# A change to a kernel

A Trainium2 kernel in raw Bass. Each change is traced through the code before it is run; then its result is given, and at the end why.

## The inputs

From the reference program:

~~~python
D_MODEL = 1024
BATCH = 1
SEQ = 512
DEPTH = 4
DEC_BATCH = 8
DEC_SEQ = 1
PAST_LEN = 256
PAGE_SIZE = 128
N_MIXERS = 3
POOL_WINDOWS = (2, 4, 8, 16)
N_POOL_GROUPS = len(POOL_WINDOWS)
POOL_GROUP = D_MODEL // N_POOL_GROUPS
POOL_HIST = max(POOL_WINDOWS) - 1
CONV_WIDTH = 31
CONV_HIST = CONV_WIDTH - 1
N_HEADS = 8
HEAD_DIM = D_MODEL // N_HEADS
QK_DIM = HEAD_DIM // 2
D_FF = -(-8 * D_MODEL // (3 * 256)) * 256
QBLOCK = 128
NORM_EPS = 1e-6
MASK_VALUE = -1e30
N_POOL_LAYERS = len(range(0, DEPTH, N_MIXERS))
N_CONV_LAYERS = len(range(1, DEPTH, N_MIXERS))
N_ATTN_LAYERS = len(range(2, DEPTH, N_MIXERS))
kernel_name = "pool_conv_diffattn_hybrid_step"
~~~

The reference program's inputs, by name, type and shape:

~~~text
x_prompt: float32 [1, 512, 1024]
x_sample: float32 [8, 1, 1024]
state_pool: float32 [2, 8, 15, 1024]
state_conv: float32 [1, 8, 30, 1024]
cache_k: float32 [1, 20, 128, 8, 2, 64]
cache_v: float32 [1, 20, 128, 8, 128]
page_table: int32 [8, 2]
norm_mix: float32 [4, 1024]
norm_ffn: float32 [4, 1024]
pool_w: float32 [2, 4, 256, 256]
pool_scale: float32 [2, 1024]
conv_w_in: float32 [1, 1024, 2048]
conv_b_in: float32 [1, 2048]
conv_dw: float32 [1, 31, 1024]
conv_dw_b: float32 [1, 1024]
conv_ln_g: float32 [1, 1024]
conv_ln_b: float32 [1, 1024]
conv_w_out: float32 [1, 1024, 1024]
conv_b_out: float32 [1, 1024]
attn_w_qkv: float32 [1, 1024, 3072]
attn_q_norm: float32 [1, 64]
attn_k_norm: float32 [1, 64]
attn_lq1: float32 [1, 64]
attn_lk1: float32 [1, 64]
attn_lq2: float32 [1, 64]
attn_lk2: float32 [1, 64]
attn_subln: float32 [1, 128]
attn_w_o: float32 [1, 1024, 1024]
ffn_w_gate: float32 [4, 1024, 2816]
ffn_w_up: float32 [4, 1024, 2816]
ffn_w_down: float32 [4, 2816, 1024]
~~~

## The kernel

This version passes the check below. Parts that the changes do not touch are left out, as marked.

~~~python
import math
from contextlib import ExitStack
import numpy as np
import concourse.bass as bass
from concourse import mybir
F32 = mybir.dt.float32
F32R = mybir.dt.float32r
I32 = mybir.dt.int32
ALU = mybir.AluOpType
ACT = mybir.ActivationFunctionType
AX = mybir.AxisListType
P = 128
# ... lines 13 to 15 left out
T = SEQ + DEC
HALF = T // 2
# ... lines 18 to 29 left out
PLAIN = 3
PAIRS_OF = (range(0, FH - PLAIN), range(FH - PLAIN, 2 * FH - PLAIN))
PAIRS = 2 * FH - PLAIN
LOADS, DOWN, DOWN_M = [], [], []
_u, _m = 2 * PLAIN, 2 * PLAIN
# ... lines 35 to 44 left out
ORDER = [("pool0", 2, 8), ("ffn0", FFN_UNITS, FFN_TILES), ("conv_in", 16, 16), ("conv_out", 8, 8),
         ("ffn1", FFN_UNITS, FFN_TILES), ("qkv", 24, 24), ("w_o", 8, 8),
         ("ffn2", FFN_UNITS, FFN_TILES), ("pool1", 2, 8), ("ffn3", FFN_UNITS, FFN_TILES)]
# ... lines 48 to 83 left out
    for layer in range(4):
# ... lines 85 to 98 left out
MIX = {"pool0": 0, "conv": 9, "attn": 17, "pool1": 26}
# ... lines 100 to 107 left out
STORED = {"pool0": 2, "conv": 4, "attn": 4 + 2 * HEADS, "pool1": 6 + 2 * HEADS, "end": 4 + 2 * HEADS + 2 * KT}
# ... lines 109 to 135 left out
def trunk_step(nc, x_prompt, x_sample, state_pool, state_conv, cache_k, cache_v, page_table,
# ... lines 137 to 143 left out
    with ctx:
# ... lines 145 to 192 left out
        xn0 = take("xn0", [P, KT, HALF])
        xn0_hi = take("xn0_hi", [P, KT, HALF], F32R)
        xt_at = take.end
        xt = take("xt", [P, 3, 4, HALF])
# ... lines 197 to 204 left out
        xn1 = take("xn1", [P, KT, HALF])
        xt3 = take("xt3", [P, 4, HALF])
# ... lines 207 to 254 left out
        conv = take("conv", [P, KT, T])
# ... lines 256 to 353 left out
        stored, moved, last_stored = sem("stored"), sem("moved"), sem("last_stored")
# ... lines 355 to 384 left out
        w_summed, x_scaled, x_summed = sem("w_summed"), sem("x_scaled"), sem("x_summed")
        xs_hi_ok, xs_lo_ok = sem("xs_hi_ok"), sem("xs_lo_ok")
        begun_ok, joined = sem("begun_ok"), sem("joined")
        XS = ((xn0, xn0_hi, xn0_lo, slice(0, 4)), (xn0, xn0_hi, xn0_lo, slice(4, 8)), (xt, xt_hi, xt_lo, 1),
              (xt, xt_hi, xt_lo, 0), (xt, xt_hi, xt_lo, 2))
        XS = [(own[:, k], hi[:, k], lo[:, k]) for own, hi, lo, k in XS]
        XS += [(xn1[:, 4:8], late_hi[:, 1], late_lo[:, 1]), (xt3[:], late_hi[:, 0], late_lo[:, 0])]
# ... lines 392 to 411 left out
        TP = {"start": 0, "conv": 12, "pool1": 18, "end": 34}
        @block.sync
        def _(sp):
# ... lines 415 to 425 left out
            def load_ffn(layer):
# ... lines 427 to 433 left out
                for l, (kind, n, g) in enumerate(LOADS):
# ... lines 435 to 440 left out
                    if kind == "pair":
                        src = gate_up(g, PLAIN + n)
                    elif n < 2 * PLAIN:
# ... lines 444 to 461 left out
            def shifted(j):
# ... lines 463 to 466 left out
                for f in range(16 if j < 3 else BY_SP):
                    to, src = shift(j, f)
                    sp.dma_start(to, src).then_inc(glu_in[j % 2], 16)
# ... lines 470 to 536 left out
            sp.wait_ge(stored, 16 * STORED["end"])
        @block.tensor
        def _(pe):
# ... lines 540 to 573 left out
            def batch(b, parts, dst=None):
                if b >= 2:
                    pe.wait_ge(tp_taken, b - 1)
                to = bank[b % 2]
                for cols, src in parts:
                    rows_n, cols_n = src.shape[0], src.shape[-1]
                    last = pe.transpose(to[0:cols_n, cols:cols + rows_n], src, ident[0:rows_n, 0:rows_n])
# ... lines 581 to 677 left out
            def keep_warm(to, src):
                pe.matmul(to, ident, src, start=True, stop=True)
# ... lines 680 to 684 left out
            def start_tile(n, k, to, taken):
                if taken:
                    pe.wait_ge(tp_taken, taken)
                for b in range(4):
                    pe.wait_ge(rows_in[b], 16)
                    last = pe.transpose(to[:, b * P:(b + 1) * P], x_rows[:, b, k * P:(k + 1) * P], ident)
# ... lines 691 to 697 left out
            def ffn(layer):
                u, m0, r = UNIT[f"ffn{layer}"], TILE[f"ffn{layer}"], 2 * layer + 1
                first_unit(At(u), At(m0), r, XIN[r])
                for j in range(1, 2 * PLAIN):
# ... lines 702 to 713 left out
                def seven_blocks(j, tiles_done):
                    J = PAIRS * layer + j
                    if j >= 2:
                        pe.wait_ge(h_ready, FT * layer + PLAIN + j - 1)
# ... lines 718 to 754 left out
            def turn_tile(layer, m0, m):
                pe.wait_ge(evacuated, m0 + DOWN_M[1] + m + 1)
                src, tb = (x[:, m, :], TP["pool1"] + 2 * m) if layer == 2 else (x_out[:, m % 4, :], TP["end"] + 2 * m)
# ... lines 758 to 763 left out
            def stacked(j, to):
# ... lines 765 to 768 left out
                for r in range(ROUNDS):
                    rows = P if r < ROUNDS - 1 else 32 * (SHIFTS - 1)
                    for c in range(4):
                        last = pe.matmul(to[32 * c:32 * c + 32, :], diag_z[j % 3][0:rows, r, c, :],
                                         glu_z[j % 2][0:rows, c, SHIFTS * r:SHIFTS * r + SEQ], start=r == 0, stop=r == ROUNDS - 1)
                last.then_inc(tile_stacked, 1)
            def conv_mixer():
                u, m0 = UNIT["conv_in"], TILE["conv_in"]
                for i in range(KT):
                    for half in range(2):
# ... lines 779 to 783 left out
                        if n == 12:
                            pe.wait_ge(tp_taken, TP["conv"] + 4)
# ... lines 786 to 788 left out
                    if i in (1, 2):
                        pe.wait_ge(hist_in, 48)
                        for b in range(2 * i - 2, 2 * i):
                            batch(TP["conv"] + b, [(240 * k + 120 * t, chist_rows[:, t, (2 * b + k) * P:(2 * b + k + 1) * P])
# ... lines 793 to 797 left out
                for b in range(2):
                    tails(TP["conv"] + 4 + b, glu, SEQ, TAIL_C, b)
# ... lines 800 to 802 left out
                sources = [conv[:, 4, :], conv[:, 5, :], conv[:, 2, :], sq[:, 1, :], conv[:, 6, :]]
                last_tile = conv[:, KT - 1, :]
# ... lines 805 to 846 left out
                for k in range(KT + 2):
                    for i, t in ((0, k), (1, k - 2)):
                        if 0 <= t < KT:
                            if i == 0:
                                pe.wait_ge(mix_hi_ok, MIX["conv"] + t + 1)
# ... lines 852 to 855 left out
                                pe.wait_ge(mix_lo_ok, MIX["conv"] + t + 1)
# ... lines 857 to 865 left out
            def attention():
# ... lines 867 to 920 left out
                def turn_back(h):
                    pe.wait_ge(o_scaled, h + 1)
                    if h >= 3:
                        pe.wait_ge(mix_lo_ok, MIX["attn"] + h - 2)
# ... lines 925 to 961 left out
                pe.wait_ge(tp_taken, TP["conv"] + 6)
# ... lines 963 to 1053 left out
                def half_unit(i, h):
                    n, m = At(UNIT["w_o"] + i), At(TILE["w_o"] + i)
                    for k in range(KT):
# ... lines 1057 to 1059 left out
                        if (i, h) == (0, 0) and k >= 6:
                            pe.wait_ge(mix_lo_ok, MIX["attn"] + k + 1)
# ... lines 1062 to 1064 left out
                pe.wait_ge(mix_lo_ok, MIX["attn"] + 6)
                for i in range(2):
                    half_unit(i, 0)
                pe.wait_ge(mix_lo_ok, MIX["attn"] + 1 + HEADS)
# ... lines 1069 to 1090 left out
        def _(act):
# ... lines 1092 to 1167 left out
                high(1)
                if q == 0:
                    split(At(0))
                    take_tile(6, 4, bank6[:])
                act.wait_ge(smp_ready, q + 1)
                act.activation(mix_hi[:, :, SEQ:T], smp_diff[:], ACT.Copy).then_inc(mix_hi_ok, 1)
                high(2)
                high(3)
                if q == 0:
                    split(At(1))
                next_tile(0)
                next_tile(1)
                high(4)
                high(5)
                if q == 0:
                    take_tile(7, 5, bank7[:])
                next_tile(2)
                next_tile(3)
                high(6)
                high(7)
                if q == 0:
                    take_tile(8, 6, bank6[:])
                    take_tile(9, 7, bank7[:])
                    take_batch(10, vec[:, P:2 * P], bank6[:, 0:P])
                    take_batch(11, vec[:, 2 * P:379], bank7[:, 0:123])
                next_tile(4)
                next_tile(5)
                high_next(6)
                high_next(7)
                squares(r, At(6), 6)
                split(At(u + 3))
                squares(r, At(7), 7)
            def take_tile(n, k, src):
                take_batch(n, x[:, k, 0:SEQ], src)
            def ffn(layer):
                u, m0, r = UNIT[f"ffn{layer}"], TILE[f"ffn{layer}"], 2 * layer + 1
                token_scale(r)
                if layer == 0:
                    act.wait_ge(lam_sums, 2)
                    act.activation(lam_tmp[:, QK:QK + 2], lam_tmp[:, QK:QK + 2], ACT.Exp).then_inc(lam_exps, 1)
                if layer == 2:
                    act.wait_ge(stored, 16 * STORED["attn"])
                if layer % 3 == 0:
                    act.wait_ge(state_ready, 2 * (layer // 3) + 2)
                def x_high(b):
                    act.wait_ge(x_scaled, layer + 1)
                    if X_SUMMED[b]:
                        act.wait_ge(x_summed, 4 * layer + X_SUMMED[b])
                    own, hi, _ = XS[b]
                    act.activation(hi, own, ACT.Copy).then_inc(xs_hi_ok, 1)
                def high(j, b):
                    q, J = raw_of_pair(layer, j), PAIRS * layer + j
                    if b < 2:
                        act.wait_ge(landed[q.slot(4)], (q.turn(4).v + 1) * 16)
                    elif b == 6:
                        act.wait_ge(landed[(q + 1).slot(4)], ((q + 1).turn(4).v + 1) * 16)
                    else:
                        act.wait_ge(w_summed, 4 * J + (3, 1, 2, 4)[b - 2])
                    act.activation(block_w(j, b)[0], block_of(b, q), ACT.Copy).then_inc(blk_hi, 1)
                def h_high(f):
                    act.wait_ge(h_ready, FT * layer + f + 1)
                    act.activation(h_hi[:, f % FH, :], h2[:], ACT.Copy).then_inc(h_hi_ok, 1)
                for c in range(PLAIN):
                    n, f = At(u + 2 * c), FT * layer + c
                    if c + 1 < PLAIN:
                        split(n + 2)
                    else:
                        for b in range(3):
                            high(0, b)
                    act.wait_ge(evacuated, m0 + 2 * c + 1)
                    act.activation(silu2[:], gate_n[:], ACT.Silu).then_inc(sg_ready, 1)
                    if c + 1 < PLAIN:
                        split(n + 3)
                    else:
                        for b in (3, 4):
                            high(0, b)
                        x_high(4)
                        act.wait_ge(units_done, u + 2 * PLAIN)
                        for b in (5, 6):
                            x_high(b)
# ... lines 1248 to 1254 stand in the diff
                    for b in range(7):
                        if b == 3:
                            act.wait_ge(joined, 4 * J + 1)
                            act.activation(silu2[:, 0:HALF], silu2[:, 0:HALF], ACT.Silu)
                        if b == 6:
                            act.wait_ge(joined, 4 * J + 4)
                            act.activation(silu2[:, HALF:T], silu2[:, HALF:T], ACT.Silu).then_inc(sg_ready, 1)
                        act.wait_ge(blk_done, 7 * J + b + 1)
                        if b in (0, 2, 4):
                            if J:
                                act.wait_ge(joined, 4 * J - 3 + b // 2)
                            if j == 0 and b == 0:
                                act.wait_ge(sg_ready, FT * layer + PLAIN)
                            act.activation(begun[b // 2][:], pair[:, J % 2, 0:HALF], ACT.Copy).then_inc(begun_ok, 1)
                        if b == (0 if j else 2) and j != PAIRS_OF[1][0]:
                            h_high(f - 1)
                        ahead(b)
                    if last:
                        h_high(f)
                gain = {0: V_MIX + 8, 1: V_MIX + 16, 2: None, 3: None}[layer]
                def down_first():
                    for c in range(KT):
                        n = At(u + DOWN[0] + 2 * c)
                        if c + 1 < KT:
                            split(n + 2, 768)
                            split(n + 3, 640)
                        else:
                            j = PAIRS_OF[1][0]
                            for b in range(3):
                                high(j, b)
                            act.wait_ge(units_done, n.start + 1)
                            for b in (3, 4):
                                high(j, b)
                            act.wait_ge(units_done, n.start + 2)
                            for b in (5, 6):
                                high(j, b)
                def down(i):
                    for c in range(4):
                        n, m = at(u + DOWN[1] + 2 * c, 8, i), at(c, 4, i)
                        last = i != 0 and c == 3 if layer >= 2 else False
                        if n.i is not None or n.start + 2 < UNITS:
                            split(n + 2, 1024 if layer < 2 and c == 3 or last else 768)
                        if layer >= 2 and i + c:
                            take_turned(layer, m.start - 1)
                        if layer == 2 and m.start == KT - 1:
                            updated(r + 1, m0 + DOWN_M[1], m, c, gain)
                        if n.i is not None or n.start + 3 < UNITS:
                            split(n + 3, 1024 if layer < 2 and c == 3 or last else 640)
                        if layer < 2 or layer == 2 and m.start < KT - 1:
                            updated(r + 1, m0 + DOWN_M[1], m, c, gain)
                for half in range(2):
                    for j in PAIRS_OF[half]:
                        last = j == PAIRS_OF[half][-1]
                        def ahead(b):
                            if not last:
                                high(j + 1, b)
                            elif b in (4, 6):
                                split(At(u + DOWN[half] + b // 2 - 2), (768, 640)[b // 2 - 2])
                        join(j, ahead, last)
                    if half == 0:
                        down_first()
                    elif layer < 2:
                        with act.Fori(0, 2) as i:
                            down(i)
                    else:
                        if layer == 2:
                            act.wait_ge(h_lo_ok, 3 * FT)
                        for i in range(2):
                            down(i)
                        if layer == 3:
                            take_turned(layer, KT - 1)
            def take_turned(layer, m):
                tb = TP["pool1" if layer == 2 else "end"] + 2 * m
                cols = slice(m * P, (m + 1) * P)
                if layer == 2:
                    take_batch(tb, x_turned[:, :, cols], bank6[:, :].rearrange("p (b c) -> p b c", b=4))
                    take_batch(tb + 1, xs_l[:, cols], bank7[0:DEC, 0:P])
                else:
                    take_batch(tb, y_sb[:, m, 0:SEQ], bank6[:, :])
                    take_batch(tb + 1, y_sb[0:DEC, m, SEQ:SEQ + P], bank7[0:DEC, 0:P])
            def conv_mixer():
# ... lines 1336 to 1339 left out
                def products(f0, f1):
                    for f in range(f0, min(f1, TAPS * len(POOL_TILES))):
                        t, w = divmod(f, TAPS)
                        i = POOL_TILES[t]
                        if w == 0:
                            act.wait_ge(glu_ready, i + 1)
                            act.activation(conv[:, i, 0:SEQ], glu[:, i, 0:SEQ], ACT.Identity, scale=tap(0, i),
# ... lines 1347 to 1352 left out
                def take_sum(j, summed):
                    k = PE_TILES[j]
                    act.wait_ge(tile_stacked, j + 1)
                    act.activation(conv[:, k, 0:SEQ], summed[:], ACT.Identity,
                                   bias=vec[:, V_DWB + k:V_DWB + k + 1]).then_inc(conv_pe_ready, 1)
                for i in range(KT):
# ... lines 1359 to 1372 left out
                    if i in (1, 2):
                        for b in range(2 * i - 2, 2 * i):
                            take_batch(TP["conv"] + b, hist_c[:, 2 * b:2 * b + 2, :, 0:HIST_C],
# ... lines 1376 to 1379 left out
                for f in range(BY_SP, 16):
                    to, src = shift(3, f)
                    act.dma_start(to, src).then_inc(glu_in_act, 16)
                act.wait_ge(stored, 16 * STORED["pool0"])
                for b in range(2):
                    take_batch(TP["conv"] + 4 + b, stage[0:TAIL_C, 512 * b:512 * b + 512], bank[b % 2][0:TAIL_C, :])
                take_sum(2, pair[:, 0, :])
                take_sum(3, acc[:, 2, :])
                for k in range(KT):
                    act.wait_ge(cent, k + 1)
                    act.activation(glu[:, k, 0:T], conv[:, k, :], ACT.Square).then_inc(csq, 1)
# ... lines 1391 to 1393 left out
                for k in range(KT):
                    act.wait_ge(cnorm, k + 1)
                    act.activation(conv[:, k, :], glu[:, k, 0:T], ACT.Silu, scale=vec[:, V_LNG + k:V_LNG + k + 1],
                                   bias=vec[:, V_LNB + k:V_LNB + k + 1]).then_inc(cact, 1)
                    act.wait_ge(cact, k + 1)
                    act.activation(mix_hi[:, k, :], conv[:, k, :], ACT.Copy).then_inc(mix_hi_ok, 1)
# ... lines 1400 to 1402 left out
            def attention():
# ... lines 1404 to 1440 left out
                for h in range(HEADS + 2):
# ... lines 1442 to 1445 left out
                    if 1 <= h <= HEADS:
# ... lines 1447 to 1449 left out
                        for j, to in enumerate((k_tok, v_tok)):
                            act.activation(to[:, g % 2], pair[:, j, :].rearrange("p (b c) -> p b c", b=4), ACT.Copy).then_inc(t_taken, 1)
# ... lines 1452 to 1540 left out
        def _(dve):
# ... lines 1542 to 1546 left out
            def split(n, cols=1024):
# ... lines 1548 to 1550 left out
                dve.tensor_tensor(w_lo[n.slot(2)][:, 0:cols], raw[:, raw_of(n).slot(4), 0:cols],
                                  w_hi[n.slot(2)][:, 0:cols].bitcast(F32), ALU.subtract).then_inc(split_lo, 1)
# ... lines 1553 to 1555 left out
            def next_low(xi, m, gain):
                dve.wait_ge(xin_hi_ok, m.v + (8 * xi + 1))
                g = vec[:, gain + m.start:gain + m.start + 1] if m.i is None else vec[:, bass.ds((m + gain).v, 1)]
                dve.scalar_tensor_tensor(tile_of(xin_lo, m), tile_of(x, m), g, tile_of(xin_hi, m).bitcast(F32),
                                         ALU.mult, ALU.subtract).then_inc(xin_lo_ok, 1)
            def pool(q):
# ... lines 1562 to 1564 left out
                def low(m):
                    dve.wait_ge(mix_hi_ok, mix + m + 1 + (m > 1))
                    dve.scalar_tensor_tensor(mix_lo[:, m, 0:SEQ], pair[:, m % 2, :], vec[:, gain + m:gain + m + 1],
                                             mix_hi[:, m, 0:SEQ].bitcast(F32), ALU.mult, ALU.subtract).then_inc(mix_lo_ok, 1)
# ... lines 1569 to 1586 left out
                def low_next(m):
                    if q and m == 6:
                        dve.wait_ge(stored, 16 * STORED["pool1"])
# ... lines 1590 to 1624 left out
                dve.tensor_tensor(mix_lo[:, :, SEQ:T], smp_diff[:], mix_hi[:, :, SEQ:T].bitcast(F32), ALU.subtract)\
# ... lines 1626 to 1643 left out
                update(3)
                low(6)
                low(7)
                update(4)
                update(5)
                low_next(2)
                low_next(3)
                update(6)
                update(7)
                for m in range(4, KT):
                    low_next(m)
                split(At(u + 3))
                if q == 0:
                    dve.wait_ge(rows_in[4], 16)
                    state_rows(0)
            def lambdas():
                dve.wait_ge(lam_exps, 1)
                step(dve.tensor_tensor(neg_lam[:], lam_tmp[:, QK + 1:QK + 2], lam_tmp[:, QK:QK + 1], ALU.subtract))
                step(dve.tensor_scalar(neg_lam[:], neg_lam[:], -LAMBDA_INIT, None, ALU.add))
                step(dve.tensor_scalar(sub_gain[:], vec[:, V_SUB:V_SUB + 1], 1.0 - LAMBDA_INIT, None, ALU.mult))
                dve.wait_ge(consts_in, 16)
                step(dve.scalar_tensor_tensor(half_sign[:], const[:, C_HALF + 1:C_HALF + 2], neg_lam[:], const[:, C_HALF:C_HALF + 1],
                                              ALU.mult, ALU.add))
            def ffn(layer):
                u, m0, r = UNIT[f"ffn{layer}"], TILE[f"ffn{layer}"], 2 * layer + 1
                dve.wait_ge(rstd_ready, r + 1)
                if layer == 2:
                    dve.wait_ge(stored, 16 * STORED["attn"])
                if layer % 3 == 0:
                    dve.wait_ge(state_ready, 2 * (layer // 3) + 2)
                def scaled(k):
                    g = vec[:, V_FFN + 8 * layer + k:V_FFN + 8 * layer + k + 1]
                    for h, to in enumerate((xn0, xn1)):
                        cols = slice(h * HALF, (h + 1) * HALF)
                        last = dve.scalar_tensor_tensor(to[:, k, :], x[:, k, cols], g, rstd[:, cols], ALU.mult, ALU.mult)
                    return last
                def x_low(b):
                    dve.wait_ge(xs_hi_ok, 7 * layer + b + 1)
                    if X_READ[b]:
                        dve.wait_ge(x_summed, 4 * layer + X_READ[b])
                    own, hi, lo = XS[b]
                    dve.tensor_tensor(lo, own, hi.bitcast(F32), ALU.subtract).then_inc(xs_lo_ok, 1)
                def w_sum_2(j):
                    q, J = raw_of_pair(layer, j), PAIRS * layer + j
                    gate, up = (raw[:, (q + g).slot(4), :] for g in range(2))
                    for g in range(2):
                        dve.wait_ge(landed[(q + g).slot(4)], ((q + g).turn(4).v + 1) * 16)
                    if J:
                        dve.wait_ge(blk_lo, 7 * J - 2)
                    dve.tensor_tensor(w_sum[:, 0, :], up[:, 0:512], up[:, 512:1024], ALU.add).then_inc(w_summed, 1)
                    dve.tensor_tensor(w_sum[:, 2, :], gate[:, 0:512], up[:, 0:512], ALU.subtract).then_inc(w_summed, 1)
                    dve.wait_ge(w_summed, 4 * J + 1)
                    dve.tensor_tensor(w_sum[:, 1, :], w_sum[:, 0, :], gate[:, 0:512], ALU.subtract).then_inc(w_summed, 1)
                def w_sum_4(j):
                    q, J = raw_of_pair(layer, j), PAIRS * layer + j
                    dve.wait_ge(w_summed, 4 * J + 3)
                    if J:
                        dve.wait_ge(blk_lo, 7 * J - 1)
                    dve.tensor_tensor(w_sum[:, 3, :], raw[:, q.slot(4), 512:1024], w_sum[:, 1, :], ALU.subtract).then_inc(w_summed, 1)
                def low(j, b):
                    dve.wait_ge(blk_hi, 7 * (PAIRS * layer + j) + b + 1)
                    hi, lo = block_w(j, b)
                    dve.tensor_tensor(lo, block_of(b, raw_of_pair(layer, j)), hi.bitcast(F32), ALU.subtract).then_inc(blk_lo, 1)
                def h_low(f):
                    dve.wait_ge(h_hi_ok, FT * layer + f + 1)
                    dve.tensor_tensor(h_lo[:, f % FH, :], h2[:], h_hi[:, f % FH, :].bitcast(F32), ALU.subtract).then_inc(h_lo_ok, 1)
                for c in range(PLAIN):
                    n, f = At(u + 2 * c), FT * layer + c
                    if c + 1 == PLAIN:
                        w_sum_2(0)
                        w_sum_4(0)
                    dve.wait_ge(units_done, n.start + 1)
                    if c:
                        dve.wait_ge(sg_ready, f)
                    dve.tensor_tensor(halves(gate_n[:]), accumulator(At(0)), halves(rstd[:]), ALU.mult).then_inc(evacuated, 1)
                    if c + 1 < PLAIN:
                        split(n + 2)
                    else:
                        for b in range(4):
                            low(0, b)
# ... lines 1724 to 1729 stand in the diff
                        low(0, 4)
                        x_low(4)
                        for b in (5, 6):
                            x_low(b)
                            low(0, b)
                    dve.wait_ge(sg_ready, f + 1)
                    dve.wait_ge(evacuated, m0 + 2 * c + 2)
                    dve.tensor_tensor(h2[:], up2[:], silu2[:], ALU.mult).then_inc(h_ready, 1)
                    if c + 1 < PLAIN:
                        split(n + 3)
                        h_low(c)
                    else:
                        w_sum_2(1)
                    if c == 0:
# ... lines 1744 to 1757 stand in the diff
                    gate_0, only_t1, gate_1 = (block_bank(J, b) for b in (1, 3, 5))
                    for b in range(7):
                        dve.wait_ge(blk_done, 7 * J + b + 1)
                        if b == 1:
                            dve.wait_ge(begun_ok, 3 * J + 1)
                            dve.tensor_tensor(silu2[:, 0:HALF], gate_0, begun[0][:], ALU.add).then_inc(joined, 1)
                        if b == 3:
                            dve.wait_ge(begun_ok, 3 * J + 2)
                            dve.tensor_tensor(with_t1[:], only_t1, begun[1][:], ALU.add).then_inc(joined, 1)
                        if b == 4:
                            dve.wait_ge(begun_ok, 3 * J + 3)
                            dve.tensor_tensor(up_1, only_t1, begun[2][:], ALU.add).then_inc(joined, 1)
                        if b == 5:
                            dve.wait_ge(joined, 4 * J + 2)
                            dve.tensor_tensor(silu2[:, HALF:T], gate_1, with_t1[:], ALU.add).then_inc(joined, 1)
                        if b == 6:
                            dve.wait_ge(sg_ready, FT * layer + f + 1)
                            dve.wait_ge(joined, 4 * J + 3)
                            dve.tensor_tensor(h2[:, HALF:T], up_1, silu2[:, HALF:T], ALU.mult)
                            dve.tensor_tensor(h2[:, 0:HALF], block_bank(J, 6), silu2[:, 0:HALF], ALU.mult).then_inc(h_ready, 1)
                        ahead(b)
                        if not last and b == 0:
                            w_sum_4(j + 1)
                        if b == (0 if j else 2) and j != PAIRS_OF[1][0]:
                            h_low(f - 1)
                        if b == 5 and j + 2 <= PAIRS_OF[j >= PAIRS_OF[1][0]][-1]:
                            w_sum_2(j + 2)
                    if last:
                        h_low(f)
                gain = {0: V_MIX + 8, 1: V_MIX + 16, 2: None, 3: None}[layer]
                def down_first():
                    for c in range(KT):
                        n = At(u + DOWN[0] + 2 * c)
                        j = PAIRS_OF[1][0]
                        if c + 1 < KT:
                            split(n + 2, 768)
                        else:
                            w_sum_2(j)
                            w_sum_4(j)
                            for b in range(5):
                                low(j, b)
                        dve.wait_ge(units_done, n.start + 2)
                        dve.tensor_tensor(halves(x[:, c, :]), accumulator(At(c)), halves(x[:, c, :]), ALU.add).then_inc(evacuated, 1)
                        if c + 1 < KT:
                            split(n + 3, 640)
                        else:
                            for b in (5, 6):
                                low(j, b)
                            w_sum_2(j + 1)
                def down(i):
                    for c in range(4):
                        n, m = at(u + DOWN[1] + 2 * c, 8, i), at(c, 4, i)
                        last = i != 0 and c == 3 if layer >= 2 else False
                        if n.i is not None or n.start + 2 < UNITS:
                            split(n + 2, 1024 if layer < 2 and c == 3 or last else 768)
                        dve.wait_ge(units_done, (n + 2).v)
                        out = tile_of(x, m) if layer < 3 else x_out[:, c, :]
                        dve.tensor_tensor(halves(out), accumulator(At(c)), halves(tile_of(x, m)), ALU.add)\
                           .then_inc(evacuated, 1)
                        if n.i is not None or n.start + 3 < UNITS:
                            if layer == 2 and n.i is None and m.start == KT - 1:
                                dve.wait_ge(sq_ready, 48)
                                dve.wait_ge(sq_added, 47)
                                dve.tensor_tensor(sqacc[:], sqacc[:], sq[:, 1, :], ALU.add).then_inc(sq_added, 1)
                            split(n + 3, 1024 if layer < 2 and c == 3 or last else 640)
                        if gain is not None:
                            next_low(XIN[r + 1], m, gain)
                for half in range(2):
                    for j in PAIRS_OF[half]:
                        last = j == PAIRS_OF[half][-1]
                        def ahead(b):
                            if not last:
                                low(j + 1, b)
                            elif b in (4, 6):
                                split(At(u + DOWN[half] + b // 2 - 2), (768, 640)[b // 2 - 2])
                        join(j, ahead, last)
                    if half == 0:
                        if layer == 0:
                            lambdas()
                        down_first()
# ... lines 1838 to 1843 left out
            def conv_mixer():
# ... lines 1845 to 1854 left out
                def taps(f0, f1):
                    for f in range(f0, f1):
# ... lines 1857 to 1860 left out
                        out = conv[:, i, 0:SEQ] if w == TAPS - 1 else tap_sum
# ... lines 1862 to 1869 left out
                def samples(half):
# ... lines 1871 to 1875 left out
                    step(dve.tensor_reduce(conv[:, k, SEQ:T], prod_s[:], AX.X, ALU.add))
                    b = vec[:, V_DWB + 4 * half:V_DWB + 4 * half + 4].unsqueeze(2).to_broadcast([P, KT // 2, DEC])
                    dve.tensor_tensor(conv[:, k, SEQ:T], conv[:, k, SEQ:T], b, ALU.add).then_inc(conv_s_ready, 1)
# ... lines 1879 to 1900 left out
                dve.tensor_tensor(sq[:, 1, 0:SEQ], conv[:, 0, 0:SEQ], conv[:, 1, 0:SEQ], ALU.add).then_inc(conv_summed, 1)
                dve.wait_ge(conv_summed, 1)
                dve.tensor_tensor(sq[:, 1, 0:SEQ], sq[:, 1, 0:SEQ], conv[:, 3, 0:SEQ], ALU.add).then_inc(conv_summed, 1)
                dve.wait_ge(glu_ready, KT)
                dve.wait_ge(tp_taken, TP["conv"] + 4)
# ... lines 1906 to 1908 left out
                dve.tensor_tensor(sq[:, 1, SEQ:T], conv[:, 0, SEQ:T], conv[:, 1, SEQ:T], ALU.add).then_inc(conv_summed, 1)
                dve.wait_ge(conv_summed, 3)
                dve.tensor_tensor(sq[:, 1, SEQ:T], sq[:, 1, SEQ:T], conv[:, 3, SEQ:T], ALU.add).then_inc(conv_summed, 1)
                dve.wait_ge(cmean, 1)
                for k in range(KT):
                    dve.tensor_tensor(halves(conv[:, k, :]), halves(conv[:, k, :]), acc[:, 0:2, 0:HALF], ALU.subtract).then_inc(cent, 1)
                dve.wait_ge(crstd, 1)
                for j in range(KT + 2):
                    if j < KT:
                        dve.tensor_tensor(glu[:, j, 0:T], conv[:, j, :], sq[:, 0, :], ALU.mult).then_inc(cnorm, 1)
                    if j >= 2:
                        k = j - 2
                        dve.wait_ge(mix_hi_ok, MIX["conv"] + k + 1)
                        dve.tensor_tensor(mix_lo[:, k, :], conv[:, k, :], mix_hi[:, k, :].bitcast(F32), ALU.subtract).then_inc(mix_lo_ok, 1)
# ... lines 1923 to 1929 left out
            def attention():
# ... lines 1931 to 2048 left out
                def head_low(h):
                    dve.wait_ge(mix_hi_ok, MIX["attn"] + 1 + h)
                    dve.scalar_tensor_tensor(mix_lo[:, h, 0:SEQ], acc[:, TURN_BANK[h], :], sub_gain[:], mix_hi[:, h, 0:SEQ].bitcast(F32),
                                             ALU.mult, ALU.subtract).then_inc(mix_lo_ok, 1)
# ... lines 2053 to 2090 left out
                dve.wait_ge(mix_hi_ok, MIX["attn"] + HEADS + 1)
                for t in range(2):
                    here = slice(SEQ + 4 * t, SEQ + 4 * t + 4)
                    ins = dve.scalar_tensor_tensor(mix_lo[:, :, here],
                                                   bank7[:, 0:R].rearrange("p (g u h) -> p u h g", g=4, u=4)[:, t], sub_gain[:],
                                                   mix_hi[:, :, here].bitcast(F32), ALU.mult, ALU.subtract)
# ... lines 2097 to 2112 left out
        def _(pool_e):
# ... lines 2114 to 2128 left out
            def state_rows(q):
                out = POOL_IN[q][4]
                if q:
                    pool_e.wait_ge(units_done, UNIT["pool1"])
# ... lines 2133 to 2136 left out
                pool_e.dma_start(pool_state_p[q, 0], out[P - HIST_P:P, :]).then_inc(stored, 16)
                pool_e.dma_start(pool_state_s[q, :, HIST_P - 1, :], out[0:DEC, :]).then_inc(stored, 16)
            def store_stage(b, hist, states_p, states_s):
                pool_e.wait_ge(tp_taken, b)
                pool_e.dma_start(states_p, stage[0:hist, :]).then_inc(stored, 16)
                pool_e.dma_start(states_s, stage[hist:hist + DEC, :]).then_inc(stored, 16)
# ... lines 2143 to 2166 left out
            for q in range(2):
# ... lines 2168 to 2180 left out
                for t, i in enumerate(POOL_TILES):
                    out = conv[:, i, 0:SEQ]
# ... lines 2183 to 2198 left out
                store_stage(TP["conv"] + 6, HIST_C, conv_state_p[0, 0], conv_state_s[0, :, HIST_C - 1, :])
# ... lines 2200 to 2203 left out
                def save(dst, h, src):
                    to = dst[:].rearrange("p (g u h) -> p h u g", g=4, u=4)
                    pool_e.tensor_copy(to[:, h, 0:2, :], src[:, SEQ:T].rearrange("p (u g) -> p u g", u=2)).then_inc(saved_s, 1)
                pool_e.wait_ge(consts_in, 16)
                pool_e.wait_ge(stored, 16 * STORED["conv"])
# ... lines 2209 to 2242 left out
                for b in range(DEC):
                    rows_b = slice(sample_row(b), sample_row(b) + HEADS)
                    pool_e.dma_start(k_rows_s[0, b, 0].rearrange("h c d -> h (c d)"), ks_rows_sb[rows_b, :]).then_inc(stored, 16)
                    pool_e.dma_start(v_rows_s[0, b, 0], vs_rows_sb[rows_b, :]).then_inc(stored, 16)
                add_squares(5)
                add_squares(6)
            for m in range(KT - 1):
                tb = TP["end"] + 2 * m
                pool_e.wait_ge(tp_taken, tb + 1)
                pool_e.dma_start(y_prompt[0].rearrange("(b p) c -> p b c", p=P)[:, :, m * P:(m + 1) * P],
                                 y_sb[:, m, 0:SEQ].rearrange("p (b c) -> p b c", b=4)).then_inc(stored, 16)
                pool_e.wait_ge(tp_taken, tb + 2)
                pool_e.dma_start(y_sample[:, 0, m * P:(m + 1) * P], y_sb[0:DEC, m, SEQ:SEQ + P]).then_inc(stored, 16)
# ... lines 2256 to 2281 left out
~~~

## The check

Each version is built for the chip and then run in the instruction-level simulator with its race detector on. The run must end, and the outputs must be finite and agree with the reference within bounds. A version can fail by a data race, a semaphore race, a deadlock, NaN or inf, wrong values, a read of memory that it has not written, or a refusal by the build. The simulator fills memory that was never written with NaN and refuses most reads of bytes that still belong to an earlier tile.

## Change 1, to the kernel above

~~~diff
--- before.py
+++ after.py
@@ -1248,7 +1248,7 @@
                             high(0, b)
                     if c + 1 < PLAIN:
                         h_high(c)
-                    for b in ((1, 2, 3) if c + 2 == PLAIN else (0,) if c + 3 == PLAIN else ()):
+                    for b in (range(4) if c + 2 == PLAIN else ()):
                         x_high(b)
                 def join(j, ahead, last):
                     J, f = PAIRS * layer + j, PLAIN + j
@@ -1724,6 +1724,14 @@
                     if c == 0:
                         for k in range(4):
                             scaled(k)
+                    if c == 1:
+                        dve.wait_ge(x_scaled, layer + 1)
+                        dve.wait_ge(stored, 16 * STORED[("pool0", "conv", "attn", "pool1")[layer]])
+                        for to, a, b, made in ((xt[:, 0], xn1[:, 0:4], xn0[:, 0:4], 0), (xt[:, 1], xn1[:, 4:8], xt[:, 0], 1),
+                                         (xt3[:], xn0[:, 4:8], xt[:, 1], 2), (xt[:, 2], xn1[:, 4:8], xn1[:, 0:4], 0)):
+                            if made:
+                                dve.wait_ge(x_summed, 4 * layer + made)
+                            dve.tensor_tensor(to, a, b, ALU.subtract).then_inc(x_summed, 1)
                     dve.wait_ge(units_done, n.start + 2)
                     dve.tensor_tensor(halves(up2[:]), accumulator(At(1)), halves(rstd[:]), ALU.mult).then_inc(evacuated, 1)
                     if c + 1 == PLAIN:
@@ -1744,14 +1752,7 @@
                         for k in range(4, KT):
                             last = scaled(k)
                         last.then_inc(x_scaled, 1)
-                        dve.wait_ge(x_scaled, layer + 1)
-                        dve.wait_ge(stored, 16 * STORED[("pool0", "conv", "attn", "pool1")[layer]])
-                        for to, a, b, made in ((xt[:, 0], xn1[:, 0:4], xn0[:, 0:4], 0), (xt[:, 1], xn1[:, 4:8], xt[:, 0], 1),
-                                         (xt3[:], xn0[:, 4:8], xt[:, 1], 2), (xt[:, 2], xn1[:, 4:8], xn1[:, 0:4], 0)):
-                            if made:
-                                dve.wait_ge(x_summed, 4 * layer + made)
-                            dve.tensor_tensor(to, a, b, ALU.subtract).then_inc(x_summed, 1)
-                    for b in ((1, 2, 3) if c + 2 == PLAIN else (0,) if c + 3 == PLAIN else ()):
+                    for b in (range(4) if c + 2 == PLAIN else ()):
                         x_low(b)
                 def join(j, ahead, last):
                     J, f = PAIRS * layer + j, PLAIN + j
~~~

### Trace

1. Hunks in order.
   - ACT `ffn`: `x_high(0)` moves from c=0 to c=1, giving `range(4)` there. It touches `xn0`, `xt`, `xn0_hi`, `xt_hi`, `xs_hi_ok`.
   - DVE, lines 1724 on: the four subtractions, with their `x_scaled` and `stored` waits, now sit at c=1 between `split(n + 2)` and the wait for `units_done, n.start + 2`. They touch `xt`, `xt3`, `xn0`, `xn1`, `x_summed`.
   - DVE, lines 1744 on: the same block leaves the end of c=0, and `x_low(0)` moves to c=1.

2. Counts. PLAIN is 3. ACT formerly ran block 0 at c=0, 1 to 3 at c=1 and 4, 5, 6 at c=2; now it runs 0 to 3 at c=1. The order 0 to 6 is unchanged, so `7 * layer + b + 1` still names block b: in layer 0, 1 to 4 at c=1 and 5 to 7 at c=2. DVE runs the same order, so `xs_lo_ok` keeps its numbering. `x_summed` still rises by four per layer, from DVE only.

3. Does DVE read unscaled data? At c=0 `scaled(0..3)` and `scaled(4..7)` still run, with `last.then_inc(x_scaled, 1)`. At c=1 `dve.wait_ge(x_scaled, layer + 1)` comes before the first subtraction. Between the increment and this wait DVE runs only the c=1 gate evacuation and `split(4)`, neither of which reads `xn0` or `xn1`. The Trainium skill's VectorE page says DRAIN does not make a same-engine read-after-write safe, and this explicit wait supplies the order.

4. Dependencies among the four. Sum 2 reads `xt[:, 0]` and waits 4*layer+1; sum 3 reads `xt[:, 1]` and waits 4*layer+2; sum 4 reads only `xn1`. Those waits travelled with the block. All operands are SBUF fp32 of four by HALF, as before; no PSUM bank is involved.

5. What did the removed waits guard at c=0? `stored` covered `x_low(0)` and all later DVE work. Now c=1's `gate_n` write and `split(4)` run before it. Could these touch bytes a store still reads? At c=0 `gate_n`, `split(2)` and `split(3)` already preceded the old wait, and they cover both `w_lo` slots. No new buffer is exposed; `xt` and `xt3` writes and `x_low(0)` remain behind the wait.

6. Is there a deadlock at c=1? DVE needs `stored` at 16 times 2, 4, 20 or 22. The shown stores wait on `tp_taken`, or on `units_done` at `UNIT["pool1"]`, and those that make up these counts are all of stages before this `ffn`; none of those waits on `x_summed` or on an FFN evacuation. ACT meanwhile does `split(4)`, waits for `evacuated` m0+3, which DVE raises before the sums, and does the Silu. DVE then takes unit 3's accumulator and waits `sg_ready`. ACT `h_high(1)` waits `h_ready` FT*layer+2, which DVE gives without any x block. The cycle is absent: `x_high(0..3)` follow, then `x_low(0..3)`.

7. Does PE need block 0 early? `for j in range(1, 2 * PLAIN)` covers the plain units before `seven_blocks`; the body lines are left out. ACT's `act.wait_ge(units_done, u + 2 * PLAIN)` stands before blocks 5 and 6, so all plain units finish before the x set is even complete, in the old order too.

8. Can ACT overwrite sources before the later sums read them? In c=1 `h_high(1)` waits for `h2` of c=1, which DVE issues after the sums, so `x_high(0..3)` start after the sums were issued and, DVE being strict FIFO with `h2` reported complete, after they ran. This is tighter than before. Blocks 5 and 6, writing `late_hi`, remain in c=2.

9. Lifetimes. `xt`, `xt3` and the hi and lo copies become live later. Only `xn1[:, 0:4]` and `xn0[:, 0:4]` must survive longer as sum sources, across c=1's `gate_n` and `split(4)`. Could `gate_n` overlay them? `scaled(0..3)` writes them at c=0 while ACT's Silu of `gate_n` may still be reading; an overlay would already be an unordered access. `w_lo` is likewise read by PE then.

10. Did `x_low(0)` at c=0 order anything else? The next `gate_n` write has its own `sg_ready` wait (`if c:`), `h2` is covered by `h_low(0)`'s `h_hi_ok` wait, and `silu2` by ACT's `h_ready` wait. Nothing leaned on it.

11. Weighing: no fault was found on any traced path. The riskiest new access is the c=1 read of `xn0` and `xn1` by the moved subtractions; `dve.wait_ge(x_scaled, layer + 1)` closes it, and `x_summed` closes the chain. The left-out overlays are the remaining doubt. The forecast is a pass.

Verdict before the run: it passes the check (chance of passing: 91 in 100).

### Result

The version passed the check. It also gave the right result on a Trainium2 chip.

## Why change 1 passed

A near version deadlocked:

~~~text
DeadlockException: Deadlock detected!
simulate(): machine quiescent with 7 timeline(s) still parked — deadlock:
  Core 0: DVE waits for an instruction of its own.
  The program has branches, so an instruction said to be still to come may never run.
  Core 0: DVE is stuck at I-23004 (TensorTensor, kernel.py:1685): x_summed (Sem244) is 0 and must be >= 1. DVE I-23013 (TensorTensor, kernel.py:1734) would add 1, but comes 6 instructions after this wait, on the same engine; 15 more instructions would add to it.
[cut]
~~~

From that version to this one:

~~~diff
--- before.py
+++ after.py
@@ -1249,5 +1249,5 @@
                     if c + 1 < PLAIN:
                         h_high(c)
-                    for b in ((1, 2, 3) if c + 2 == PLAIN else (0,) if c + 3 == PLAIN else ()):
+                    for b in (range(4) if c + 2 == PLAIN else ()):
                         x_high(b)
                 def join(j, ahead, last):
@@ -1753,5 +1753,5 @@
                             last = scaled(k)
                         last.then_inc(x_scaled, 1)
-                    for b in ((1, 2, 3) if c + 2 == PLAIN else (0,) if c + 3 == PLAIN else ()):
+                    for b in (range(4) if c + 2 == PLAIN else ()):
                         x_low(b)
                 def join(j, ahead, last):
~~~

The place most easily broken is the order of `x_low(0)` against the sums on DVE's one in-order queue. `x_low` does `if X_READ[b]: dve.wait_ge(x_summed, 4 * layer + X_READ[b])`, and DVE alone increments `x_summed`, in the moved loop.

The near version already had that loop under `if c == 1:`, but its tuple still gave `(0,) if c + 3 == PLAIN`, so `x_low(0)` ran at c=0, ahead of every sum. The message shows it: DVE is stuck at I-23004 with `x_summed` 0 and needing 1, while I-23013, the first to add, comes later on the same engine. By the printed line numbers, line 1685 is the subtraction in `x_low` and line 1734 is the one in the moved loop, and block 0 is the only `x_low` before the sums, so I-23004 is the subtraction in `x_low(0)`; the `X_READ` table is left out, and the needed 1 comes from the message.

`for b in (range(4) if c + 2 == PLAIN else ()):` now places blocks 0 to 3 at the end of c=1, after all four sums, so the wait can be met. The rule is from code and message: a wait must follow its increment when one in-order engine supplies both. The matching ACT edit keeps ACT's block order the same as DVE's. This version passed in the simulator and on the chip.

The trace in hindsight. The forecast was right. Step 6 comes nearest, placing `x_low(0..3)` after the sums, but neither it nor step 2 cites the `X_READ` wait in `x_low`, which is why block 0 had to move.

Step 6 goes beyond the printed lines in "The shown stores wait on `tp_taken`, or on `units_done`": the `k_rows_s` and `v_rows_s` stores, and `state_rows(0)`'s stores, have no such wait printed, so part of its claim rests on left-out lines.

Steps 7 and 9 also rest on left-out lines: PE's unit bodies and the buffer overlays. The passing runs leave no fault seen there. The STORED values 2, 4, 20 and 22 recount correctly.

To carry over. When a block that raises a semaphore moves later on an in-order engine, list every wait on that semaphore on the same engine, helper functions with conditional waits included, and check that each now comes after the increment.
